# A change to a kernel

A Trainium2 kernel in Tile. Each change is traced through the code before it is run; then its result is given, and at the end why.

## The inputs

From the reference program:

~~~python
D_MODEL = 1024
BATCH = 1
SEQ = 256
DEPTH = 1
N_META = 16
DN_HEADS = 4
DN_HEAD_DIM = 128
DN_WIDTH = DN_HEADS * DN_HEAD_DIM
DN_CONV = 4
DN_CHUNK = 64
SB_HEADS = 8
SB_HEAD_DIM = 64
SB_WIDTH = SB_HEADS * SB_HEAD_DIM
SB_BLOCK = 128
N_BRANCH = 2
IN_COLS = 4 * DN_WIDTH + 2 * DN_HEADS + 3 * SB_WIDTH + N_BRANCH * D_MODEL
SPLIT_POINTS = [3 * DN_WIDTH, 4 * DN_WIDTH, 4 * DN_WIDTH + DN_HEADS, 4 * DN_WIDTH + 2 * DN_HEADS,
                4 * DN_WIDTH + 2 * DN_HEADS + 3 * SB_WIDTH]
COL_DN_V0 = 2 * DN_WIDTH
COL_SB_V0 = 4 * DN_WIDTH + 2 * DN_HEADS + 2 * SB_WIDTH
N_GROUPS = 4
EXPERTS_PER_GROUP = 8
TOP_K_IN_GROUP = 2
EXPERT_FF = 256
DEEPNORM_ALPHA = (2.0 * DEPTH) ** 0.25
DEEPNORM_BETA = (8.0 * DEPTH) ** -0.25
LN_EPS = 1e-5
RMS_EPS = 1e-6
DEPTH_2 = 2
N_MIXERS = 3
N_HEADS = 8
HEAD_DIM = D_MODEL // N_HEADS
ROT_DIM = HEAD_DIM // 4
ROPE_THETA = 500000.0
MOBA_BLOCK = 256
MOBA_TOPK = 3
Q_CHUNK = 16
POOL_WINDOWS = (2, 4, 8, 16)
CONV_WIDTH = 3
def setup_inputs(seed=0):
    out = dict(first_inputs(seed))
    for name, value in second_inputs(seed + 1).items():
        if name != "x":
            out[name + "_2"] = value
    return out
def setup_inputs(seed=0):
    import zlib
    import numpy as np
    out = dict(_drawn_inputs(seed))
    spreads = {}
    factors = {'b_gate': 8.0,
     'dn_norm_g': 7.009,
     'router_group_b': 8.0,
     'router_expert_b': 8.0,
     'norm_mix_2': 4.647,
     'norm_final_2': 22.976,
     'norm_mlp_2': 7.479,
     'pool_scale_2': 8.0}
    for name, (base, spread) in spreads.items():
        noise = np.random.default_rng([zlib.crc32(name.encode()), seed]).standard_normal(out[name].shape)
        drawn = base * np.exp(spread * noise) if base else spread * noise
        out[name] = __import__('jax').numpy.asarray(drawn.astype(out[name].dtype))
    for name, factor in factors.items():
        out[name] = (out[name] * factor).astype(out[name].dtype)
    return out
~~~

## The kernel

This version passes the check below. Parts that the changes do not touch are left out, as marked.

~~~python
from contextlib import ExitStack, nullcontext
import numpy as np
import concourse.bass as bass
import concourse.tile as tile
from concourse import mybir
from concourse.bass import ds
from concourse._compat import with_exitstack
F32 = mybir.dt.float32
F32R = mybir.dt.float32r
I32 = mybir.dt.int32
AF = mybir.ActivationFunctionType
OP = mybir.AluOpType
AX = mybir.AxisListType
PSUM = bass.MemoryType.PSUM
D = 1024
SEQ = 256
# ... lines 17 to 21 left out
CAP = 32
# ... lines 23 to 36 left out
N_LAST1 = 2
N_LAST2 = 4
# ... lines 39 to 52 left out
def _consts():
# ... lines 54 to 56 left out
    parts = {}
    parts["ident"] = np.eye(128)
    parts["ones"] = np.ones((128, 128))
    parts["strict"] = np.where(i > j, 1.0, 0.0)
    tri = np.where(i <= j, 0.0, NEG)
    parts["iota"] = np.broadcast_to(np.arange(32.0) - 1000.0, (128, 32))
    parts["rev4"] = np.broadcast_to(4.0 - np.arange(4.0), (128, 4))
    parts["eid"] = np.broadcast_to(np.concatenate([np.arange(32) // 4, np.arange(32) % 4]).astype(float), (128, 64))
    fr = np.float32(500000.0) ** (-np.arange(0, 32, 2, dtype=np.float32) / np.float32(32.0))
    parts["freq"] = np.broadcast_to(fr[None].astype(np.float32), (128, 16))
    parts["nincl"] = np.where(i >= j, 0.0, NEG)
    for s in (1, 2, 4, 8, 16, 32, 64):
        same = (i // (2 * s)) == (j // (2 * s))
        parts[f"lev{s}"] = np.where(same & ((i // s) % 2 == 1) & ((j // s) % 2 == 0), 1.0, 0.0)
    blk = (i // 32 == j // 32) & (i % 32 < 16) & (j % 32 < 16)
    parts["nincl_m"] = np.where(blk & (i >= j), 0.0, NEG)
    parts["strict_m"] = np.where(blk & (i > j), 1.0, 0.0)
# ... lines 74 to 78 left out
    parts["sbmask"] = sb
# ... lines 80 to 83 left out
    parts["zmask"] = zm
# ... lines 85 to 87 left out
    parts["sel3"] = s3
    parts["hmask"] = (np.arange(4)[None, :] == j // 32).astype(float)
    parts["causal"] = np.concatenate([tri, np.zeros((128, 128)), tri], axis=1)
    off, o = {}, 0
    for n, a in parts.items():
        off[n] = (o, a.shape[1])
        o += a.shape[1]
    arr = np.concatenate([np.asarray(a, np.float32) for a in parts.values()], axis=1)
# ... lines 96 to 123 left out
STILL = [False] * 24 + [True] * 8 + [u for u in UP for _ in range(2)] + [True] * 2 + [u for u in UP for _ in range(2)]
# ... lines 125 to 143 left out
def host_arrays(inp):
# ... lines 145 to 176 left out
    parts = {"dn": wst(w_in[:, 0:1536]),
# ... lines 178 to 183 left out
    pre = np.stack([parts[n][i] for n, i in PRE_ORDER])
# ... lines 185 to 200 left out
    def mlp(up, down):
        u = pair(wst(up), 2).reshape(8, 2, 128, 2048)
        d = down.reshape(8, 2, 2, 128, 1024).transpose(0, 1, 3, 2, 4).reshape(8, 2, 128, 2048)
        o = [u[0]]
        for g in range(8):
            o += [u[g + 1], d[g]] if g < 7 else [d[g]]
        return np.concatenate(o, axis=0)
# ... lines 208 to 210 left out
    post = [qkv, pair(wst(f["attn_w_o_2"][0]), 2), mlp(f["mlp_w_up_2"][0], f["mlp_w_down_2"][0]),
            pw, mlp(f["mlp_w_up_2"][1], f["mlp_w_down_2"][1])]
    a["wpost"] = np.ascontiguousarray(np.concatenate(post, axis=0))
    return a
@with_exitstack
def tile_hybrid_block(ctx: ExitStack, tc: tile.TileContext, A, out, dump=None, stop=99):
    nc = tc.nc
    V, S, G, PE = nc.vector, nc.scalar, nc.gpsimd, nc.tensor
    dump = dump or (lambda *a: None)
    perm = ctx.enter_context(tc.tile_pool(name="perm", bufs=1))
    small = ctx.enter_context(tc.tile_pool(name="small", bufs=2))
    ring = ctx.enter_context(tc.tile_pool(name="ring", bufs=N_RING))
    cvt = ctx.enter_context(tc.tile_pool(name="cvt", bufs=2))
    early = ctx.enter_context(tc.tile_pool(name="early", bufs=1))
    cvp = [cvt]
    act1 = ctx.enter_context(tc.tile_pool(name="act1", bufs=1))
    cst = perm.tile([128, _NPERM], F32, name="cst")
    colv = perm.tile([128, _NV], F32, name="colv")
    wrt = perm.tile([128, 288], F32, name="wrt")
    rcb = perm.tile([128, 2, 36], F32, name="rcb")
    perm.tile([128, PAD], F32, name="pad")
    def C(n, p=slice(0, 128)):
        o, w = _COFF[n]
        return cst[p, o:o + w] if o < _NPERM else cpre[p, o - _NPERM:o - _NPERM + w]
    def col(n, i):
        o, _ = _VCOLS[n]
        return colv[:, o + i:o + i + 1]
    def row(n, pool, tag="row"):
        o, w = _ROWS[n]
        t = pool if tag is None else pool.tile([128, w], F32, tag=tag, name="row_" + n)
        src = A["rowv"]
        nc.sync.dma_start(t, bass.AP(tensor=src.tensor, offset=src.offset + o, ap=[[0, 128], [1, w]]))
        return t
    def load_chunk(dram, i, pool=None):
        t = (pool or ring).tile([128, 2048], F32, tag="w", name="wraw")
        nc.sync.dma_start(t, dram[i])
        return t
    def split_into(hi, lo, src, sub=None, after=(None, None)):
        with tc.issue_after(after[0].ins) if after[0] else nullcontext():
            S.copy(hi, src)
        with tc.issue_after(after[1].ins) if after[1] else nullcontext():
            (sub or V).tensor_tensor(lo, src, hi.bitcast(F32), op=OP.subtract)
    class Stream:
        def __init__(self, dram, n_chunks, g_halves=(), extra={}, still=()):
            self.g_halves, self.extra, self.depth, self.still = g_halves, extra, 2, still
            self.after = (None, None)
            self.dram, self.i, self.n, self.raw, self.q, self.got = dram, 0, n_chunks, [], [], 0
        def load(self, n):
            while self.got < min(n, self.n):
                self.raw.append(load_chunk(self.dram, self.got))
                self.got += 1
        def split(self):
            i, q = divmod(self.i, 2)
            self.i += 1
            if q == 0:
                self.load(i + N_RING)
                self.cur = self.raw.pop(0)
            s = slice(q * 1024, q * 1024 + 1024)
            pool, tag = self.extra.get(self.i - 1) or (cvp[self.i // 2 % len(cvp)], "cv")
            if self.still:
                o = SHIFT if self.still[self.i - 1] else 0
                w = pool.tile([128, 2048 + 64], F32R, tag=tag, name="wsplit")
                wh, wl = w[:, o:o + 1024], w[:, o + 1024:o + 2048]
            else:
                w = pool.tile([128, 2048], F32R, tag=tag, name="wsplit")
                wh, wl = w[:, :1024], w[:, 1024:]
            split_into(wh, wl, self.cur[:, s], G if self.i - 1 in self.g_halves else V, self.after)
            self.q.append((wh, wl))
        def ahead(self):
            while self.i < 2 * self.n and len(self.q) < self.depth:
                self.split()
        def half(self):
            self.ahead()
            return self.q.pop(0)
    def ws_half(stream, m0, nk, xh, xl, width, fn, newbank):
        wh, wl = stream.half()
        for q in range(8 // nk):
            p = newbank()
            for k in range(nk):
                o = (q * nk + k) * 128
                PE.matmul(p[:, :width], wh[:, o:o + 128], xh[:, k, :], start=k == 0, stop=False)
# ... lines 292 to 297 stand in the diff
        for k in range(8):
            o = slice(k * 128, k * 128 + 128)
            for (wh, wl), p in zip(ws, ps_):
                PE.matmul(p[:, :width], wh[:, o], xh[:, k, :], start=k == 0, stop=False)
                PE.matmul(p[:, :width], wl[:, o], xh[:, k, :], start=False, stop=False)
        for m, (wh, wl), p in zip(ms, ws, ps_):
            for k in range(8):
                o = slice(k * 128, k * 128 + 128)
                PE.matmul(p[:, :width], wh[:, o], xl[:, k, :], start=False, stop=k == 7)
            fn(m, p)
    def xs_half(stream, k0, nk, xh, xl, banks, t0=0):
        wh, wl = stream.half()
        for k in (k0, k0 + 1):
            w1 = wh[:, (k - k0) * 512:(k - k0 + 1) * 512]
            w2 = wl[:, (k - k0) * 512:(k - k0 + 1) * 512]
            for c in range(2):
                tsl = slice(t0 + c * 128, t0 + c * 128 + 128)
                PE.matmul(banks[c], xh[:, k, tsl], w1, start=k == 0, stop=False)
                PE.matmul(banks[c], xh[:, k, tsl], w2, start=False, stop=False)
                PE.matmul(banks[c], xl[:, k, tsl], w1, start=False, stop=k == nk - 1)
    def xs_front(stream, n, nk, xh, xl, banks):
        ws = [stream.half() for _ in range(n)]
        for part in range(2):
            for i, k in [(k // 2, k) for k in range(2 * n)]:
                w = ws[i][part][:, k % 2 * 512:k % 2 * 512 + 512]
                for x_ in (xh,) if part else (xh, xl):
                    for c in range(2):
                        PE.matmul(banks[c], x_[:, k, c * 128:c * 128 + 128], w, start=k == 0 and not part and x_ is xh,
                                  stop=part == 1 and k == nk - 1)
    RS_A, RS_C = 2.38924456, 0.703952253
    RS_Q = (-3.0 / 8.0 * RS_C ** 5, 10.0 / 8.0 * RS_C ** 3, -15.0 / 8.0 * RS_C)
    def rsqrt(x, shape):
        P, n = shape
        y = small.tile([128, 12], F32, tag="rs_y", name="rs_y")[:P, :n]
        z = small.tile([128, 12], F32, tag="rs_z", name="rs_z")[:P, :n]
        t = small.tile([128, 12], F32, tag="rs_t", name="rs_t")[:P, :n]
        ti = small.tile([128, 12], I32, tag="rs_i", name="rs_i")[:P, :n]
        V.tensor_scalar(ti, x.bitcast(I32), 1, None, op0=OP.arith_shift_right)
        V.tensor_scalar(y.bitcast(I32), ti, -1.0, float(0x5F1FFFF9), op0=OP.mult, op1=OP.add)
        V.tensor_tensor(t, y, y, op=OP.mult)
        V.tensor_tensor(t, t, x, op=OP.mult)
        V.scalar_tensor_tensor(z, t, -RS_A, y, op0=OP.add, op1=OP.mult)
        V.tensor_tensor(t, z, z, op=OP.mult)
        V.tensor_tensor(t, t, x, op=OP.mult)
        V.tensor_scalar(y, t, RS_Q[0], RS_Q[1], op0=OP.mult, op1=OP.add)
        V.tensor_tensor(y, y, t, op=OP.mult)
        V.scalar_tensor_tensor(y, y, RS_Q[2], z, op0=OP.add, op1=OP.mult)
        return y
    def rsqrt1(x):
        P = x.shape[0]
        ti = small.tile([128, 1], I32, tag="r1_i", name="r1_i", bufs=4)[:P]
        y, z, t = [small.tile([128, 1], F32, tag=f"r1_{k}", name="r1", bufs=4)[:P] for k in "yzt"]
        V.tensor_scalar(ti, x.bitcast(I32), 1, None, op0=OP.arith_shift_right)
        V.tensor_scalar(y.bitcast(I32), ti, -1.0, float(0x5F1FFFF9), op0=OP.mult, op1=OP.add)
        V.scalar_tensor_tensor(t, y, x, y, op0=OP.mult, op1=OP.mult)
        V.scalar_tensor_tensor(z, t, -RS_A, y, op0=OP.add, op1=OP.mult)
        V.scalar_tensor_tensor(t, z, x, z, op0=OP.mult, op1=OP.mult)
        V.tensor_scalar(y, t, RS_Q[0], RS_Q[1], op0=OP.mult, op1=OP.add)
        V.tensor_tensor(y, y, t, op=OP.mult)
        V.scalar_tensor_tensor(y, y, RS_Q[2], z, op0=OP.add, op1=OP.mult)
        return y
    def moments(mv, s):
        s = s if isinstance(s, list) else [s[:, 0:512], s[:, 512:1024]]
        P = s[0].shape[0]
        st = small.tile([128, 2, 6], F32, tag="bnst", name="bnst", bufs=4)
        for q in range(2):
            V.bn_stats(st[:P, q, :], s[q])
        V.bn_aggr(mv[:P], st[:P].rearrange("p a b -> p (a b)"))
        return P
    def ln_stats(s, eps=1e-5):
        mv = small.tile([128, 2], F32, tag="mv", name="mv", bufs=4)
        P = moments(mv, s)
        V.tensor_scalar(mv[:P, 1:2], mv[:P, 1:2], eps, None, op0=OP.add)
        return mv[:P, 0:1], rsqrt1(mv[:P, 1:2])
    def rescale(dst, src, mu, r, by_s):
        if not by_s:
            return V.tensor_scalar(dst, src, mu, r, op0=OP.subtract, op1=OP.mult)
        else:
            nm = small.tile([128, 1], F32, tag="nm", name="nm")[:dst.shape[0]]
            V.scalar_tensor_tensor(nm, mu, -1.0, r, op0=OP.mult, op1=OP.mult)
            return S.activation(dst, src, AF.Identity, bias=nm, scale=r)
    v3 = lambda t: t.rearrange("p (h d) -> p h d", d=128)
    HS = [slice(h * 128, (h + 1) * 128) for h in range(4)]
# ... lines 381 to 421 left out
    rows = (h0[:, 0, :], h0[:, 1, :], m_sb)
    mv3 = small.tile([128, 3, 2], F32, tag="mv3", name="mv3", bufs=1)
    G.memset(mv3, 1.0)
    for i, src in enumerate(rows):
# ... lines 426 to 429 left out
    for i, src in enumerate(rows):
        n = src.shape[0]
        front = rescale(src, src, mv3[:n, i, 0:1], r3[:n, i:i + 1], i == 1)
    wpre.after = (None, front)
    wpre.split()
    wpre.after = (None, None)
# ... lines 436 to 482 left out
        V.scalar_tensor_tensor(cv(m), cv(m), 1.0, ac, op0=OP.add, op1=OP.mult)
    st = mix.tile([128, T], F32, name="st")
    hs = mix.tile([128, 3, T], F32, name="hs")
    q32 = slice(32, 36)
    CH = ((0, 16), (16, 144), (144, 272))
    def ab_columns():
# ... lines 489 to 495 left out
        S.copy(hs[0:4, 0, :], p[0:4, :T])
# ... lines 497 to 503 left out
    def invert(At, n, levels, nm):
# ... lines 505 to 516 left out
        S.copy(X, p[:, :W])
        for s in levels:
            last = s == levels[-1]
# ... lines 520 to 526 left out
            S.copy(U, pu[:, :W])
# ... lines 528 to 531 left out
            if not last:
# ... lines 533 to 545 left out
    def delta():
# ... lines 547 to 568 left out
        for i, (a, b) in enumerate(CH):
# ... lines 570 to 573 left out
            for h in range(4):
                S.activation(junk(b - a), p[:b - a, HS[h]], AF.Square, accum_out=ssk[:b - a, i * 4 + h:i * 4 + h + 1])
# ... lines 576 to 578 left out
        for i, (a, b) in enumerate(CH):
# ... lines 580 to 587 left out
            S.copy(kT[:, :, a:b], v3(p)[:, :, :n])
        yield
        for c in range(2):
# ... lines 591 to 594 left out
            S.copy(t[:, :128], p[:, :128])
# ... lines 596 to 598 left out
        for q in (0, 32, 96):
            qs = slice(q, q + 4)
# ... lines 601 to 657 left out
        for h in range(4):
            sq = mix.tile([128, T], F32, tag="cacc", name="sq", bufs=3)
            S.activation(sq, cq[:, h, :], AF.Square)
# ... lines 661 to 669 left out
        for c in range(2):
# ... lines 671 to 674 left out
            S.copy(vr[c], v3(p))
# ... lines 676 to 678 left out
        S.copy(mrow, p[:, :256].rearrange("p (a d) -> p a d", d=128))
# ... lines 680 to 699 left out
        S.copy(Sst, p)
        oraw = mix.tile([128, 2, 512], F32, tag="cvv", name="oraw")
        yield
        for c in range(2):
# ... lines 704 to 739 left out
            for h in range(4):
                S.activation(junk(128), oraw[:, c, HS[h]], AF.Square, accum_out=ss[:, h:h + 1])
# ... lines 742 to 752 left out
    def stick(j, sb):
# ... lines 754 to 758 left out
        hps = [slice(0, 64), slice(64, 128)]
# ... lines 760 to 762 left out
        S.copy(vrow[:16, 0, :], p[:16, 0:128])
        S.copy(vrow[:, 1:3, :], p[:, 128:384].rearrange("p (a d) -> p a d", d=128))
# ... lines 765 to 767 left out
        S.activation(e, e, AF.Exp, scale=-1.0)
        S.activation(e, e, AF.Ln, bias=1.0)
        yield
        V.scalar_tensor_tensor(e, zs, 0.0, e, op0=OP.max, op1=OP.add)
# ... lines 772 to 780 left out
        for h in range(2):
# ... lines 782 to 786 left out
            S.copy(wt[:, h, :], pt[:, 0:384])
# ... lines 788 to 798 left out
    def gate(m):
        ws_half(wpre, m, 8, hh[:, :, META:], hl[:, :, META:], SEQ,
# ... lines 801 to 803 left out
    def fill():
        sb = None
        pz2 = [None, None]
        for kind, m in FILL:
            if kind == "sb":
# ... lines 809 to 811 left out
                ws_half(wpre, m, 8, hh[:, :, o:], hl[:, :, o:], T - o, lambda m_, p: S.copy(sb[:, m_ % 3, o:], p[:, :T - o]),
# ... lines 813 to 871 left out
    for n, m in enumerate(DN_ORDER):
        if n >= FRONT:
            ws_half(wpre, m, 8, hh, hl, T, dn_evac, bank)
# ... lines 875 to 900 left out
    for c in range(2):
# ... lines 902 to 906 left out
        for i in range(BS_AT[c], BS_AT[c + 1]):
            ws_half(wpre, 2 * i, 4, osh, osl, SEQ, sb_evac, bank)
# ... lines 909 to 914 left out
    for i in range(BS_AT[2], 4):
        ws_half(wpre, 2 * i, 4, osh, osl, SEQ, sb_evac, bank)
# ... lines 917 to 925 left out
    for i in range(4):
        ws_half(wpre, 2 * i, 4, odh, odl, SEQ, dn_merge, bank)
# ... lines 928 to 933 left out
    def mixed(c):
        for n in range(2):
            sl = (slice(None), c, slice(n * 512, n * 512 + 512))
            V.scalar_tensor_tensor(h0[sl], h0[sl], ALPHA, pw[n][c], op0=OP.mult, op1=OP.add)
    px.close()
    bank2 = bank4 = bank
    def accs():
        return [[bank("acc") for _ in range(2)] for _ in range(2)]
    evac_i = [0]
    def evac(dst, src):
        evac_i[0] += 1
        if evac_i[0] % 2:
            S.copy(dst, src)
# ... lines 947 to 959 left out
    for c in range(2):
        mixed(c)
        for kq in range(2):
# ... lines 963 to 965 left out
            S.copy(hT[:, c, kq * 4:kq * 4 + 4, :], v3(p))
# ... lines 967 to 978 left out
        V.tensor_tensor(o, a, b, op=op)
# ... lines 980 to 987 left out
    V.tensor_reduce(gm2, goh, axis=AX.X, op=OP.max)
# ... lines 989 to 1020 left out
    V.tensor_reduce(gs, ge_, axis=AX.X, op=OP.add)
# ... lines 1022 to 1043 left out
        V.tensor_scalar(nb, cnt, float(CAP), None, op0=OP.is_gt)
        for m_ in range(2, SEQ // CAP):
            V.scalar_tensor_tensor(nb, cnt, float(CAP * m_), nb, op0=OP.is_gt, op1=OP.add)
        V.tensor_tensor_scan(ci, nb, nb, 0.0, op0=OP.add, op1=OP.bypass)
# ... lines 1048 to 1051 left out
    def gather(g, Gt):
        xt = moe.tile([128, 8, 128], F32, tag="xt", name="xt")
        def part(k0, k1):
            p = bank2()
# ... lines 1056 to 1094 left out
        V.tensor_tensor(a1, a1, kf, op=OP.add)
# ... lines 1096 to 1105 left out
        V.tensor_scalar(act, cx, ctr, None, op0=OP.is_le)
        V.scalar_tensor_tensor(act, ci, ctr, act, op0=OP.is_gt, op1=OP.mult)
        off = rt([32], "xoff", tag="xoff")
        V.tensor_scalar(off, cx, ctr, float(CAP), op0=OP.subtract, op1=OP.mult)
# ... lines 1110 to 1125 left out
    def spare_tokens(act, off):
# ... lines 1127 to 1137 left out
        px_ = bank2()
# ... lines 1139 to 1142 left out
        xx = rt([8, CAP], "xx")
        V.tensor_tensor(xx, px_[:, :8 * CAP].rearrange("p (k s) -> p k s", s=CAP),
                        colv[:, lg:lg + 8, None].to_broadcast([128, 8, CAP]), op=OP.mult)
        V.tensor_tensor(xx, xx, colv[:, lb:lb + 8, None].to_broadcast([128, 8, CAP]), op=OP.add)
        pp = bank2()
# ... lines 1148 to 1151 left out
        return xx, pm
    def spare_block(xx, pm, weights, loop=False):
        pg = bank2()
        for k in range(8):
            if k % 2 == 0:
                w = weights(k // 2)
            PE.matmul(pg[:CAP, :], xx[:, k, :], w[:, (k % 2) * 512:(k % 2 + 1) * 512], start=k == 0, stop=k == 7)
# ... lines 1159 to 1161 left out
        pt = bank2()
# ... lines 1163 to 1165 left out
        S.copy(hT.rearrange("p q s -> p (q s)"), pt[:, :2 * CAP])
        for n in range(2):
            ys = moe.tile([128, 512], F32, tag="xt" if loop else "ys" + "hl"[n], name="xys")[:CAP]
            w = weights(4 + n)
            py = bank2()
            for q in range(2):
                PE.matmul(py[:CAP, :], hT[:, q, :], w[:, q * 512:(q + 1) * 512], start=q == 0, stop=q == 1)
            S.copy(ys, py[:CAP, :])
            for c in range(2):
                PE.matmul(ya[c][n], pm[:, c * 128:(c + 1) * 128], ys, start=False, stop=False)
        V.tensor_scalar(ctr, ctr, 1.0, None, op0=OP.add)
    def overflow(wx):
        act, off, whoi = who_is_next()
        eg, ej = where(whoi)
        xx, pm = spare_tokens(act, off)
# ... lines 1181 to 1184 left out
        spare_block(xx, pm, weights, True)
    first, place = [], []
# ... lines 1187 to 1192 left out
    def places_of(Gc):
        pP = bank2()
# ... lines 1195 to 1218 left out
    def down(py, sl, hT, w, i, c0=0):
# ... lines 1220 to 1226 left out
    for g in range(NG):
# ... lines 1228 to 1236 left out
        pg = bank2()
# ... lines 1238 to 1255 left out
                    for c in range(2):
                        for n in range(2):
                            PE.matmul(ya[c][n], ident, res[:, c, n * 512:(n + 1) * 512], start=False, stop=False)
            if k == 5:
                Pm, Pw = places_of(Gt)
                if g + 1 < NG:
                    Gt = one_hot(g + 1)
        hid = moe.tile([128, 256], F32, tag="hid", name="hid")
        S.activation(hid, pg[:, :256], AF.Silu)
        V.tensor_tensor(hid, hid, pg[:, 256:], op=OP.mult)
        if g + 1 < NG:
            xt, part = gather(g + 1, Gt)
            part(0, 4)
            part(4, 8)
        pt = bank2()
        for i in range(2):
            PE.transpose(pt[:, i * 128:(i + 1) * 128], hid[:, i * 128:(i + 1) * 128], ident)
        hT = moe.tile([128, 2, 128], F32, tag="hT", name="hT")
        evac(hT, pt[:, :256].rearrange("p (q s) -> p q s", s=128))
        full, hf = slice(0, 512), (slice(0, 256), slice(256, 512))
        py = bank2()
        for i in range(2):
            down(py, full, hT, chunk(), i)
            prefetch(n_slots)
        pend.append((g, 0, Pm, weighted([(full, py)], Pw)))
        if g < NG - 1:
            py = bank2()
            for i in range(2):
                down(py, full, hT, chunk(), i)
                prefetch(n_slots)
            flush()
            pend.append((g, 1, Pm, weighted([(full, py)], Pw)))
        else:
            warm(WARM2)
            wx = slot()
            with tc.issue_after(last_load[0].ins):
                n_x = nc.values_load(n_ext[0:1, 0:1], min_val=0, max_val=14)
            with tc.For_i(0, n_x, 1):
                overflow(wx)
            py = [bank2()[:, :256], bank2()[:, :256]]
            for i in range(2):
                w = chunk()
                for q in range(2):
                    down(py[q], hf[q], hT, w, i)
            flush()
            pend.append((g, 1, Pm, weighted(list(zip(hf, py)), Pw)))
            flush()
        if g == NG - 2:
            res = slot().rearrange("p (c d) -> p c d", d=D)
            for o, op in ((lg, OP.mult), (lb, OP.add)):
                for q in range(2):
                    p = bank2()
                    for k in range(4):
                        PE.matmul(p[:, HS[k]], colv[:, o + 4 * q + k:o + 4 * q + k + 1].to_broadcast([128, 128]), ident,
                                  start=True, stop=True)
                    for c in range(2):
                        hs_ = slice(q * 512, (q + 1) * 512)
                        V.scalar_tensor_tensor(res[:, c, hs_], p, ALPHA, (h0 if op == OP.mult else res)[:, c, hs_],
                                               op0=OP.mult, op1=op)
    with tc.issue_after(added[0].ins):
        warm(WARM3)
    mv2 = small.tile([128, 2, 2], F32, tag="mv2", name="mv2", bufs=1)
    for c in range(2):
        moments(mv2[:, c, :], ya[c])
    V.tensor_scalar(mv2[:, :, 1], mv2[:, :, 1], 1e-5, None, op0=OP.add)
    r2 = rsqrt(mv2[:, :, 1], (128, 2))
    nm = small.tile([128, 1], F32, tag="nm", name="nm")
    V.scalar_tensor_tensor(nm, mv2[:, 0, 0:1], -1.0, r2[:, 0:1], op0=OP.mult, op1=OP.mult)
    for n in range(2):
        ns = slice(n * 512, n * 512 + 512)
        S.activation(h0[:, 0, ns], ya[0][n], AF.Identity, bias=nm, scale=r2[:, 0:1])
        rows2 = V.tensor_scalar(h0[:, 1, ns], ya[1][n], mv2[:, 1, 0:1], r2[:, 1:2], op0=OP.subtract, op1=OP.mult)
    mx.close()
    r2x.close()
    post = ctx.enter_context(tc.tile_pool(name="post", bufs=1, reuse_waits="tile"))
    cvp.append(ctx.enter_context(tc.tile_pool(name="cvt2", bufs=2, reuse_waits="tile")))
    wpost = Stream(A["wpost"], 81, still=STILL)
    wpost.load(N_RING)
    def scaled(x, k, gname, xh, xl):
        S.activation(xh[:, k, :], x[:, k, :], AF.Copy, scale=col(gname, k))
# ... lines 1336 to 1344 stand in the diff
                     h0[:, c, k * 128:(k + 1) * 128], ident)
    pk = [pk[k // 2][:, (k % 2) * 256:(k % 2 + 1) * 256] for k in range(8)]
    for k in range(8):
        x3 = S.activation(xh[:, k, :], pk[k], AF.Identity, bias=gb2[:, 1, k:k + 1], scale=gb2[:, 0, k:k + 1])
        affine(k + 1, x[:, k, :], pk[k], col("ln2g", k), col("ln2b", k))
        low = V.scalar_tensor_tensor(xl[:, k, :], x[:, k, :], col("nmix0", k), xh[:, k, :].bitcast(F32),
                                     op0=OP.mult, op1=OP.subtract)
        if k % 2:
            wpost.after = (mark["ACT"] if k < 4 else high, low)
            wpost.split()
        if k == 3:
            high = x3
    wpost.after = (None, None)
    dump("h2", x)
    if stop <= 2:
        return
    def mean_square(x, m, acc):
        sq = post.tile([128, 2, SEQ], F32, tag="sq", name="sq", bufs=2)
        S.activation(sq, x[:, m - 1:m + 1, :], AF.Square)
        if not acc:
            acc.append(sq)
        elif m < 7:
            t = post.tile([128, 2, SEQ], F32, tag="acc", name="acc", bufs=2)
            G.tensor_tensor(t, acc[0], sq, op=OP.add)
            acc[0] = t
        else:
            acc.append(sq)
    def total(acc):
        t = post.tile([128, 2, SEQ], F32, tag="acc", name="acc", bufs=2)
        G.tensor_tensor(t, acc[0], acc[1], op=OP.add)
        t1 = post.tile([128, SEQ], F32, tag="acc1", name="acc1")
        G.tensor_tensor(t1, t[:, 0, :], t[:, 1, :], op=OP.add)
        return t1
    def rstd(s):
        t = small.tile([128, 2], F32, tag="ms", name="ms")
        V.tensor_scalar(t, s, 1.0 / D, 1e-6, op0=OP.mult, op1=OP.add)
        return [rsqrt1(t[:, c:c + 1]) for c in range(2)]
    def rstd_columns(acc):
        t = total(acc)
        p = bank()
        for c in range(2):
            PE.matmul(p[:, c:c + 1], t[:, c * 128:(c + 1) * 128], C("ones")[:, 0:1], start=True, stop=True)
        return rstd(p[:, :2])
    def to_rows():
        t = early.tile([128, 2048], F32, tag="w3", name="rows").rearrange("p (c d) -> p c d", d=D)
        for c in range(2):
            for n in range(2):
                p = bank()
                for k in range(4):
                    PE.transpose(p[:, HS[k]], x[:, n * 4 + k, c * 128:(c + 1) * 128], ident)
                evac(t[:, c, n * 512:(n + 1) * 512], p)
                yield t
    atx = ctx.enter_context(ExitStack())
    at = atx.enter_context(tc.tile_pool(name="at", bufs=1, reuse_waits="tile"))
    qkv_ = [early.tile([128, 2048], F32, tag=f"w{i}", name="qkv") for i in range(3)]
    qkT = [t.rearrange("p (h t) -> p h t", t=SEQ) for t in qkv_[:2]]
    vv = qkv_[2].rearrange("p (c d) -> p c d", d=D)
    oh_ = at.tile([128, 8, SEQ], F32R, name="oh")
    ol_ = at.tile([128, 8, SEQ], F32R, name="ol")
    causal = at.tile([128, 384], F32, name="causal")
    nc.sync.dma_start(causal, A["cst"][:, _NPRE:])
    SC = float(1.0 / np.sqrt(128.0))
    rs = [None, None]
    def rope_rows(n, pb):
        out_ = []
        for c in range(2):
            r = at.tile([128, 4, 128], F32, tag="qrow", name="qrow", bufs=4)
            S.activation(r.rearrange("p h d -> p (h d)"), pb[c], AF.Copy, scale=rs[c])
            sn = trig[:, 0, c, None, :].to_broadcast([128, 4, 16])
            cs = trig[:, 1, c, None, :].to_broadcast([128, 4, 16])
            t4 = at.tile([128, 4, 4, 16], F32, tag="rot", name="rot", bufs=2)
            x1, x2 = r[:, :, 0:16], r[:, :, 16:32]
            for i_, (u_, v_) in enumerate(((x1, cs), (x2, sn), (x2, cs), (x1, sn))):
                V.tensor_tensor(t4[:, i_], u_, v_, op=OP.mult)
            V.tensor_tensor(x1, t4[:, 0], t4[:, 1], op=OP.subtract)
            V.tensor_tensor(x2, t4[:, 2], t4[:, 3], op=OP.add)
            out_.append(r)
        def go():
            for c in range(2):
                p = bank4()
                for h in range(4):
                    PE.transpose(p[:, HS[h]], out_[c][:, h, :], ident)
                hf = n // 2
                evac(qkT[n % 2][:, hf * 4:hf * 4 + 4, c * 128:(c + 1) * 128], p.rearrange("p (h t) -> p h t", t=128))
        return go
    scs = {}
    def scores(h):
        p = bank4()
        PE.matmul(p[:, 0:128], qkT[0][:, h, 0:128], qkT[1][:, h, 0:128], start=True, stop=True)
        PE.matmul(p[:, 128:384], qkT[0][:, h, 128:256], qkT[1][:, h, :], start=True, stop=True)
        sc = at.tile([128, 512], F32, tag="qrow", name="sc", bufs=4)[:, :384]
        V.tensor_tensor(sc, p[:, :384], causal, op=OP.add)
        mx_ = at.tile([128, 4], F32, tag="mx", name="mx", bufs=5)
        V.tensor_reduce(mx_[:, 0:1], sc[:, 0:128], axis=AX.X, op=OP.max)
        V.tensor_reduce(mx_[:, 1:2], sc[:, 128:384], axis=AX.X, op=OP.max)
        V.tensor_scalar(mx_[:, 0:2], mx_[:, 0:2], -SC, None, op0=OP.mult)
        S.activation(sc[:, 0:128], sc[:, 0:128], AF.Exp, bias=mx_[:, 0:1], scale=SC, accum_out=mx_[:, 2:3])
        S.activation(sc[:, 128:384], sc[:, 128:384], AF.Exp, bias=mx_[:, 1:2], scale=SC, accum_out=mx_[:, 3:4])
        V.reciprocal(mx_[:, 2:4], mx_[:, 2:4])
        V.tensor_scalar(sc[:, 0:128], sc[:, 0:128], mx_[:, 2:3], None, op0=OP.mult)
        V.tensor_scalar(sc[:, 128:384], sc[:, 128:384], mx_[:, 3:4], None, op0=OP.mult)
        scs[h] = sc
    pts = {}
    def probs(h):
        p = bank4()
        for i_ in range(3):
            PE.transpose(p[:, HS[i_]], scs[h][:, HS[i_]], ident)
        pts[h] = at.tile([128, 384], F32, tag="pT", name="pT", bufs=3)
        evac(pts[h], p[:, :384])
    def values(h):
        hs_ = slice(h * 128, h * 128 + 128)
        po = bank4()
        PE.matmul(po[:, 0:256], vv[:, 0, hs_], pts[h][:, 0:256], start=True, stop=False)
        PE.matmul(po[:, 128:256], vv[:, 1, hs_], pts[h][:, 256:384], start=False, stop=True)
        split_into(oh_[:, h, :], ol_[:, h, :], po[:, :256])
    at_step = {}
    for t in HEADS.split():
        if t.isdigit():
            step = at_step[int(t[0]), int(t[1])] = []
        else:
            step.append(({"s": scores, "p": probs, "v": values}[t[0]], int(t[1])))
    def heads(n, k0):
        for f, h in at_step.get((n, k0), ()):
            f(h)
    acc = []
    for k in range(1, 8, 2):
        mean_square(x, k, acc)
    later = []
    for n in range(6):
        pb = [bank2(), bank2()]
        for k0 in range(0, 8, 2):
            if n or k0 > 2:
                xs_half(wpost, k0, 8, xh, xl, pb)
            elif k0 == 2:
                xs_front(wpost, 2, 8, xh, xl, pb)
            if n == 0 and k0 == RS_AT:
                rs[:] = rstd_columns(acc)
            if k0 == 2:
                for f in later:
                    f()
                later = []
            heads(n, k0)
        if n < 4:
            later.append(rope_rows(n, pb))
        else:
            for c in range(2):
                S.activation(vv[:, c, (n - 4) * 512:(n - 3) * 512], pb[c], AF.Copy, scale=rs[c])
    heads(6, 0)
    def residual(gname, xh, xl, acc):
        def fn(m, p):
            V.tensor_tensor(x[:, m, :], x[:, m, :], p[:, :SEQ], op=OP.add)
            scaled(x, m, gname, xh, xl)
# ... lines 1497 to 1503 stand in the diff
        ws_half(wpost, i, 8, oh_, ol_, SEQ, fn, bank2)
    atx.close()
# ... lines 1506 to 1512 stand in the diff
        r2 = post.tile([128, 64], F32, tag="r2", name="r2")[:, :2]
        def up(g):
            hh_ = post.tile([128, 4, SEQ], F32R, tag="mh", name="mhh", bufs=2)
            hl_ = post.tile([128, 4, SEQ], F32R, tag="ml", name="mhl", bufs=2)
# ... lines 1517 to 1527 stand in the diff
            PE.matmul(ac[c][n], hh_, wh, start=g == 0 and k == 0, stop=False)
            PE.matmul(ac[c][n], hh_, wl, start=False, stop=False)
            PE.matmul(ac[c][n], hl_, wh, start=False, stop=g == 7 and k == 3)
        def scale():
            p = bank2()
            for c in range(2):
                PE.matmul(p[:, c:c + 1], sums[:, c * 128:(c + 1) * 128], C("ones")[:, 0:1], start=True, stop=True)
            V.tensor_scalar(r2, p[:, :2], 1.0 / D, 1e-6, op0=OP.mult, op1=OP.add)
            V.reciprocal(r2, r2)
        quarters = [(c, n) for c in range(2) for n in range(2)]
        rows = to_rows()
        up(0)
        for g in range(8):
            if g < 7:
                up(g + 1)
            if g == 0:
                scale()
            if 0 < g < 5:
                t = next(rows)
            k = 0
            while k < 4:
                n_k = n_last if g == 7 and k + n_last == 4 else 1
                ws = [wpost.half() for _ in range(n_k)]
                for c, n in quarters:
                    for j in range(n_k):
                        down(g, k + j, ws[j], c, n)
                    if g == 7 and k + n_k == 4:
                        o = t[:, c, n * 512:(n + 1) * 512]
                        V.scalar_tensor_tensor(o, ac[c][n], r2[:, c:c + 1], o, op0=OP.mult, op1=OP.add)
                        after(c, n, o)
                k += n_k
        return t
    def square_sum(c, n, o, ss):
        sq = post.tile([128, 512], F32, tag="sq", name="sqr", bufs=2)
        S.activation(sq, o, AF.Square, scale=D ** -0.5, accum_out=ss[:, c, n:n + 1])
    def rstd_rows(c, ss):
        t = post.tile([128, 64], F32, tag="rst", name="rst")[:, :1]
        V.scalar_tensor_tensor(t, ss[:, c, 0:1], 1e-6, ss[:, c, 1:2], op0=OP.add, op1=OP.add)
        return rsqrt1(t)
    plx = ctx.enter_context(ExitStack())
    pl_ = plx.enter_context(tc.tile_pool(name="pool", bufs=1, reuse_waits="tile"))
    pmat = pl_.tile([128, 4, 272], F32, name="pmat")
    nc.sync.dma_start(pmat.rearrange("p g t -> p (g t)"), A["poolm"])
    ph = pl_.tile([128, 8, SEQ], F32R, name="ph")
    plo = pl_.tile([128, 8, SEQ], F32R, name="plo")
    ss = post.tile([128, 2, 32], F32, tag="rss", name="rss")[:, :, :2]
    def last(c, n, o):
        square_sum(c, n, o, ss)
        if n:
            r = rstd_rows(c, ss)
            if c:
# ... lines 1579 to 1585 stand in the diff
            o = k % 2 * 256 + c * 128
            PE.transpose(xt[k // 2][:, o:o + 128], rows[:, c, k * 128:(k + 1) * 128], ident)
    def windows(c):
        for k in range(8):
            g, o = k // 2, k % 2 * 256
            r = rows[:, :, k * 128:(k + 1) * 128]
            if c == 0:
                PE.matmul(pp[g][:, o:o + 128], r[:, 0, :], pmat[:, g, 0:128], start=True, stop=True)
            else:
                PE.matmul(pp[g][:, o + 128:o + 256], r[:, 1, :], pmat[:, g, 144:272], start=True, stop=False)
                PE.matmul(pp[g][:, o + 128:o + 144], r[:, 0, :], pmat[:, g, 128:144], start=False, stop=True)
    transposed(0)
    transposed(1)
    for k in range(4):
        S.copy(x[:, 2 * k:2 * k + 2, :].rearrange("p k t -> p (k t)"), xt[k])
    for g in range(4):
        pp.append(bank2())
    windows(0)
    windows(1)
    for kk in range(8):
# ... lines 1606 to 1612 stand in the diff
        for j in range(4):
            m = 4 * q + j
            p = bank4()
            for k in range(2):
                ws_ = slice((j * 2 + k) * 128, (j * 2 + k + 1) * 128)
                kk = m // 2 * 2 + k
                PE.matmul(p[:, :SEQ], wh[:, ws_], ph[:, kk, :], start=k == 0, stop=False)
                PE.matmul(p[:, :SEQ], wl[:, ws_], ph[:, kk, :], start=False, stop=False)
                PE.matmul(p[:, :SEQ], wh[:, ws_], plo[:, kk, :], start=False, stop=k == 1)
            V.scalar_tensor_tensor(x[:, m, :], p[:, :SEQ], col("pscale", m), x[:, m, :], op0=OP.mult, op1=OP.add)
            scaled(x, m, "nmlp1", xh, xl)
            if m % 2:
                mean_square(x, m, acc)
    plx.close()
    dump("x3", x)
    nf = row("norm_final", act1, "rowsA")
    ss = post.tile([128, 2, 32], F32, tag="rss", name="rss")[:, :, :2]
    fin = ctx.enter_context(tc.tile_pool(name="fin", bufs=1, reuse_waits="tile"))
    of = fin.tile([128, 2, D], F32, name="of")
    def last(c, n, o):
        square_sum(c, n, o, ss)
        G.tensor_tensor(of[:, c, n * 512:(n + 1) * 512], o, nf[:, n * 512:(n + 1) * 512], op=OP.mult)
        if n:
            r = rstd_rows(c, ss)
            for q in range(2):
                o = of[:, c, q * 512:(q + 1) * 512]
                if q:
                    S.activation(o, o, AF.Copy, scale=r)
# ... lines 1641 to 1647 stand in the diff
    nc = _bacc.Bacc("TRN2", target_bir_lowering=False, num_devices=1)
    host = host_arrays(inputs)
    arrays, aps = {}, {}
    for name, a in host.items():
        arrays[f"in_{name}_dram"] = a
        aps[name] = nc.dram_tensor(f"in_{name}_dram", a.shape, mybir.dt.from_np(a.dtype), kind="ExternalInput").ap()
    out = nc.dram_tensor("out_0_dram", (SEQ, D), F32, kind="ExternalOutput").ap()
    with tile.TileContext(nc) as tc:
        tile_hybrid_block(tc, aps, out)
    r = _run(nc, [arrays], core_ids=[0])
    return r.results[0]["out_0_dram"].reshape(1, SEQ, D)
~~~

## The check

Each version is built for the chip and then run in the instruction-level simulator with its race detector on. The run must end, and the outputs must be finite and agree with the reference within bounds. A version can fail by a data race, a semaphore race, a deadlock, NaN or inf, wrong values, a read of memory that it has not written, or a refusal by the build. The simulator fills memory that was never written with NaN and refuses most reads of bytes that still belong to an earlier tile. Tile gives a tile its slot at its first write; tiles of one tag take their slots in the order in which the code first writes them, while other ready work may be reordered; a deadlock over slots is found when the kernel is built.

## Change 1, to the kernel above

~~~diff
--- before.py
+++ after.py
@@ -292,6 +292,14 @@
                 PE.matmul(p[:, :width], wl[:, o:o + 128], xh[:, k, :], start=False, stop=False)
                 PE.matmul(p[:, :width], wh[:, o:o + 128], xl[:, k, :], start=False, stop=k == nk - 1)
             fn(m0 + q, p)
+    def ws_wide(stream, m, xx, fn, newbank):
+        wh, wl = stream.half()
+        p = newbank()
+        for k in range(8):
+            o = slice(k * 128, k * 128 + 128)
+            PE.matmul(p, wh[:, o], xx[:, k].rearrange("p q t -> p (q t)"), start=k == 0, stop=False)
+            PE.matmul(p[:, :SEQ], wl[:, o], xx[:, k, 0], start=False, stop=k == 7)
+        fn(m, p)
     def ws_front(stream, ms, xh, xl, width, fn, newbank):
         ws = [stream.half() for _ in ms]
         ps_ = [newbank() for _ in ms]
@@ -1336,9 +1344,10 @@
         V.scalar_tensor_tensor(xl[:, k, :], x[:, k, :], col(gname, k), xh[:, k, :].bitcast(F32),
                                op0=OP.mult, op1=OP.subtract)
     def parts():
-        return (post.tile([128, 8, SEQ], F32R, tag="xh", name="xh"), post.tile([128, 8, SEQ], F32R, tag="xl", name="xl"))
+        xx = post.tile([128, 8, 2, SEQ], F32R, tag="xx", name="xx")
+        return xx, xx[:, :, 0], xx[:, :, 1]
     x = post.tile([128, 8, SEQ], F32, name="x")
-    xh, xl = parts()
+    xx, xh, xl = parts()
     pk = [bank() for _ in range(4)]
     for k, c in [(k, c) for k in range(8) for c in range(2)]:
         PE.transpose(pk[k // 2][:, (k % 2) * 256 + c * 128:(k % 2) * 256 + c * 128 + 128],
@@ -1497,7 +1506,7 @@
             if m % 2:
                 mean_square(x, m, acc)
         return fn
-    xh, xl = parts()
+    xx, xh, xl = parts()
     acc = []
     fn = residual("nmlp0", xh, xl, acc)
     for i in range(8):
@@ -1506,7 +1515,7 @@
     dump("x1", x)
     if stop <= 3:
         return
-    def mlp(xh, xl, acc, n_last, after):
+    def mlp(xx, acc, n_last, after):
         ac = [[bank4("acc") for _ in range(2)] for _ in range(2)]
         hb = {}
         sums = total(acc)
@@ -1517,11 +1526,12 @@
             hb[g] = (hh_, hl_)
             def fn(m, p):
                 t = post.tile([128, SEQ], F32, tag="relu", name="relu", bufs=3)
-                S.activation(t, p[:, :SEQ], AF.Relu)
-                V.tensor_tensor(t, t, t, op=OP.mult)
+                V.tensor_tensor(t, p[:, :SEQ], p[:, SEQ:], op=OP.add)
+                S.activation(t, t, AF.Relu)
+                S.activation(t, t, AF.Square)
                 split_into(hh_[:, m, :], hl_[:, m, :], t)
             for m in range(4):
-                ws_half(wpost, m, 8, xh, xl, SEQ, fn, bank2)
+                ws_wide(wpost, m, xx, fn, bank2)
         def down(g, k, w, c, n):
             hh_, hl_ = [t[:, k, c * 128:(c + 1) * 128] for t in hb[g]]
             wh, wl = [t[:, n * 512:(n + 1) * 512] for t in w]
@@ -1579,7 +1589,7 @@
                 S.activation(pmat[:, :, 144:], pmat[:, :, 144:], AF.Copy, scale=r)
             else:
                 V.tensor_scalar(pmat[:, :, :144], pmat[:, :, :144], r, None, op0=OP.mult)
-    rows = mlp(xh, xl, acc, N_LAST1, last)
+    rows = mlp(xx, acc, N_LAST1, last)
     xt, pp = [bank2() for _ in range(4)], []
     def transposed(c):
         for k in range(8):
@@ -1606,7 +1616,7 @@
         p = pp[kk // 2][:, kk % 2 * 256:kk % 2 * 256 + 256]
         S.activation(ph[:, kk, :], p, AF.Copy, scale=col("nmix1", kk))
         V.scalar_tensor_tensor(plo[:, kk, :], p, col("nmix1", kk), ph[:, kk, :].bitcast(F32), op0=OP.mult, op1=OP.subtract)
-    xh, xl = parts()
+    xx, xh, xl = parts()
     acc = []
     for q in range(2):
         wh, wl = wpost.half()
@@ -1641,7 +1651,7 @@
                 else:
                     V.tensor_scalar(o, o, r, None, op0=OP.mult)
                 nc.sync.dma_start(out[c * 128:(c + 1) * 128, q * 512:q * 512 + 512], o)
-    mlp(xh, xl, acc, N_LAST2, last)
+    mlp(xx, acc, N_LAST2, last)
 def kernel(**inputs):
     import concourse.bacc as _bacc
     from concourse.bass_utils import run_bass_kernel_spmd as _run
~~~

### Trace

1. The hunks in the diff's order.
 - `ws_wide`: new. It takes one stream half, one bank `p`, and issues 16 matmuls. The moving operands are `xx[:, k]` flattened to 512 columns and `xx[:, k, 0]` of 256 columns.
 - `parts`: one F32R tile `[128, 8, 2, SEQ]`, tag `xx`, replaces tags `xh` and `xl`. It returns the tile and two views.
 - Three callers (after `x`, before `residual`, in the pool stage) unpack three values.
 - `mlp` takes `xx` in place of `xh, xl`; both calls are changed.
 - `fn` in `up`: a VectorE add of two halves of `p`, then two ScalarE activations in place, replaces a ScalarE Relu from PSUM and a VectorE square.
 - `ws_half(...)` in `up` becomes `ws_wide(...)`.

2. Space. Per partition the new tile is 8·2·256·4 = 16384 bytes. The two old tiles were 8·256·4 = 8192 bytes each, 16384 together. The pool does not grow, and `relu` keeps its 1 KiB tile and three buffers.

3. Shapes of the views. `xx[:, :, 0]` is `[128, 8, 256]` with a step of 512 elements over k, and `xx[:, :, 1]` is the same shifted by 256. `scaled` writes `xh[:, k, :]`, one contiguous run of 256, and `xl[:, k, :]` the next run. So `xx[:, k]` is 512 contiguous elements, high part then low part, and the rearrange `p q t -> p (q t)` merges q with step 256 and t with step 1. Attention reads `xh[:, k, tsl]` and `xl[:, k, tsl]` with `tsl` inside 256. In bounds.

4. Who writes `xx` before `ws_wide` reads it? First MLP: `residual` calls `scaled(x, m, ...)` for m = 0, then a middle m = 4, then 7. Each writes `xh[:, m, :]` and `xl[:, m, :]`, so all 16 runs are written under the second `xx`. Second MLP: the loop over q and j gives m = 0..7 and again calls `scaled`. The local name is passed in, `mlp(xx, acc, N_LAST1, last)` and `mlp(xx, acc, N_LAST2, last)`. Every byte is written first.

5. Can the single slot of tag `xx` deadlock? The first `xx` is last read by the QKV `xs_half` calls, n = 5. The second is first written in `residual`, whose matmuls read `oh_`, `ol_`, not the old tile. The second is last read in `up(7)`; the third is first written after the pool matmuls, which read `ph`, `plo`. Each first write needs only earlier reads to finish. No cycle follows.

6. The bank and its flags. `bank2()` is used elsewhere as 512 columns (`pg[:, 256:]`, `down(py, full, ...)` with `full = slice(0, 512)`), so `p` unsliced is one 2 KiB bank, matching the 512-column limit. At k = 0 the wide matmul has `start=True` over all 512 columns: it overwrites wh·xh into 0..255 and wh·xl into 256..511. The next adds wl·xh into 0..255. At k = 4 both add. At k = 7 the wide matmul has `stop=False`, and the narrow one ends with `stop=True` over 0..255 only. Is the upper half left open in a harmful way? The Trainium skill's page on PSUM states that `last_mm` has no observable effect and that a synchronised read in the middle of a group is allowed. The values in both halves are complete, and the sum of the halves is the three products of the old form.

7. Stationary operands. `wh[:, o:o + 128]` and `wl[:, o:o + 128]` with o = 0, 512, 896 lie inside 1024. The chunk order matches `ws_half` with nk = 8, where q = 0 only, and `fn(m, p)` receives the same m. Four calls use four halves, as before, so the stream count is unchanged.

8. The new evacuation: `V.tensor_tensor(t, p[:, :SEQ], p[:, SEQ:], op=OP.add)`. The output `t` is a new SBUF tile of 256 columns. Both tensor inputs are slices of `p`, a PSUM tile. Is that operand pair legal for VectorE? The Trainium skill's PSUM page says that a VectorE instruction may take at most one tensor input from PSUM, and that with two the chip reads the second as zeros without an error. The listed exceptions are pointer scalars and two match instruction pairs; `tensor_tensor` add is neither.
 The printed VectorE instructions checked here have at most one tensor from PSUM: `V.tensor_tensor(hid, hid, pg[:, 256:], ...)`, `V.scalar_tensor_tensor(x[:, m, :], p[:, :SEQ], col(...), x[:, m, :], ...)`, and the `pw[n][c]` and `ac[c][n]` adds. The pair is new with this change.

9. What follows from that operand pair? If a check of operands stands in the build, the kernel is refused at the first `fn`. If none does and the simulator follows the chip, wh·xl becomes zero: values stay finite, with an error of the size of the low part of x. If neither models the rule, the sum is right. No printed line decides which; the operand itself is outside the stated rule.

10. The rest of `fn`. `S.activation(t, t, AF.Relu)` then `S.activation(t, t, AF.Square)` act in place on SBUF, in dependency order kept by Tile, and give relu(sum)². `split_into` then reads `t` on ScalarE and VectorE. The tile is written before each read. `relu` has three buffers, each freed by the VectorE subtract of its own m, so a fourth trip needs only the first trip's reads. The bank is now held until the VectorE add rather than the ScalarE Relu; its release depends on that read alone.

11. Weighing. Space, slots, indices, flags and data order close. The add with two PSUM tensor inputs is met on every schedule and breaks an operand rule. The forecast is a refusal of that operand pair when the kernel is built; lost low-order products, or a pass if nothing enforces the rule, are the less likely readings.

Verdict before the run: the build refuses it (chance of passing: 24 in 100).

### Result

The version was refused by the build.

~~~text
AssertionError: tensor_tensor: in0 and in1 cannot both be in PSUM; an instruction reads at most one non-scalar input from PSUM (copy one to SBUF first)
  line 1549, in mlp: up(0)
  line 1534, in up: ws_wide(wpost, m, xx, fn, bank2)
  line 302, in ws_wide: fn(m, p)
  line 1529, in fn: V.tensor_tensor(t, p[:, :SEQ], p[:, SEQ:], op=OP.add)
~~~

## Trying a fix

Step 8 found it. The refused call at line 1529 gives `tensor_tensor` `p[:, :SEQ]` as in0 and `p[:, SEQ:]` as in1, both PSUM. A repair can bring one half to SBUF first; the existing `t` can carry it. The other printed VectorE calls need no change.

~~~diff
--- before.py
+++ after.py
@@ -1527,5 +1527,6 @@
             def fn(m, p):
                 t = post.tile([128, SEQ], F32, tag="relu", name="relu", bufs=3)
-                V.tensor_tensor(t, p[:, :SEQ], p[:, SEQ:], op=OP.add)
+                S.copy(t, p[:, SEQ:])
+                V.tensor_tensor(t, p[:, :SEQ], t, op=OP.add)
                 S.activation(t, t, AF.Relu)
                 S.activation(t, t, AF.Square)
~~~

The add now has one PSUM input and one SBUF input, and keeps the sum. Its output covers exactly its second input, and Tile orders copy, add, Relu and Square by their use of `t`. No tile or bank is added. The upper half never sees `stop=True`, but `values` already reads columns 0 to 127 of `po` that way and passes. What remains is a slot or ordering fault hidden behind the refusal, which seems unlikely. Chance of passing: 90 in 100.

The patched version passed the check.

The run confirms that the patched version builds and passes the check; it was not run on a chip. The patch cures the fault for the check: the sum is kept and the add has one PSUM input. `ws_wide`, the `xx` layout and the in-place activations stay. It adds one instruction to each `fn` call, which now reads the bank twice, first by `S.copy` and then by the add. The printed code shows no other place to mend.

## Why change 1 failed

The deciding rule is that a VectorE instruction takes at most one tensor input from PSUM; the build's message prints it, and the Trainium skill's page on PSUM states it too. Two slices of one tile count as two inputs. Before the change, one bank region collected all three products, so the matmuls did the addition and `S.activation(t, p[:, :SEQ], AF.Relu)` read a single PSUM operand.

On a chip. The build refuses this version, so no program exists and nothing reaches a chip.

The trace in hindsight. Step 8 decided it, and its reading of the operand pair holds. Step 9 left open whether a check of operands stands in the build; the message settles that it does, at the first `fn`. The numbers recount: 8·2·256·4 = 16384 bytes equals twice 8192, and the 16 matmuls of one `ws_wide` call fill one 512-column bank. The failing build stopped before the single `xx` slot of step 5, the upper half of step 6 without a `stop=True` of its own and the in-place activations of step 10 could be put to the test. The patched version keeps all three and passes the check. The code prints `bank2 = bank4 = bank` but leaves out the definition of `bank`, so step 6 inferred its width from uses.

To carry over. When a change gives a VectorE instruction two tensor inputs, as when one PSUM accumulation is split into two column ranges that are added afterwards, check that at most one of them comes from PSUM, even where both are slices of one tile. A pointer scalar does not count.
